# A change to a kernel

A Trainium2 kernel in raw Bass. Each change is traced through the code before it is run; then its result is given, and at the end why.

## The inputs

From the reference program:

~~~python
D_MODEL = 1024
BATCH = 1
SEQ = 256
DEPTH = 1
DEC_BATCH = 8
DEC_SEQ = 16
PAST_LEN = 256
CHUNK = 64
D_MIX = D_MODEL
GDN_HEADS = 4
GDN_HEAD_DIM = 128
GDN_WIDTH = GDN_HEADS * GDN_HEAD_DIM
QKV_CONV_WIDTH = 4
CONF_WIDTH = D_MIX - GDN_WIDTH
DW_CONV_WIDTH = 31
N_EXPERTS = 32
TOP_K = 4
D_EXPERT = 1024
SWIGLU_LIMIT = 7.0
SWIGLU_ALPHA = 1.702
MOE_BLOCK = 128
RMS_EPS = 1e-6
LN_EPS = 1e-5
L2_EPS = 1e-6
QKV_COLS = 3 * GDN_WIDTH
Z_COLS = GDN_WIDTH
BETA_COLS = GDN_HEADS
DECAY_COLS = GDN_HEADS
GLU_COLS = 2 * CONF_WIDTH
D_IN_PROJ = QKV_COLS + Z_COLS + BETA_COLS + DECAY_COLS + GLU_COLS
SPLITS = (QKV_COLS, QKV_COLS + Z_COLS, QKV_COLS + Z_COLS + BETA_COLS,
          QKV_COLS + Z_COLS + BETA_COLS + DECAY_COLS)
kernel_name = "hymba_gdn_conformer_moe_stream_step"
_drawn_inputs = setup_inputs
def setup_inputs(seed: int = 0) -> dict:
    key = jax.random.key(seed)
    ks = jax.random.split(key, 32)
    f32 = jnp.float32
    nrm = lambda k, shape, s: jax.random.normal(k, shape, f32) * s
    dt = jnp.exp(jax.random.uniform(ks[10], (DEPTH, GDN_HEADS), f32, np.log(1e-3), np.log(1e-1)))
    return {
        "x_prompt": nrm(ks[0], (BATCH, SEQ, D_MODEL), 1.0),
        "x_sample": nrm(ks[1], (DEC_BATCH, DEC_SEQ, D_MODEL), 1.0),
        "state_gdn": nrm(ks[2], (DEPTH, DEC_BATCH, GDN_HEADS, GDN_HEAD_DIM, GDN_HEAD_DIM), 0.1),
        "state_qkv_conv": nrm(ks[3], (DEPTH, DEC_BATCH, QKV_CONV_WIDTH - 1, QKV_COLS), 1.0),
        "state_dwconv": nrm(ks[4], (DEPTH, DEC_BATCH, DW_CONV_WIDTH - 1, CONF_WIDTH), 0.5),
        "norm_mix_g": 1.0 + nrm(ks[5], (DEPTH, D_MODEL), 0.02),
        "w_in": nrm(ks[6], (DEPTH, D_MODEL, D_IN_PROJ), D_MODEL ** -0.5),
        "w_conv_qkv": nrm(ks[7], (DEPTH, QKV_CONV_WIDTH, QKV_COLS), QKV_CONV_WIDTH ** -0.5),
        "a_log": jnp.log(jax.random.uniform(ks[8], (DEPTH, GDN_HEADS), f32, 1.0, 16.0)),
        "dt_bias": dt + jnp.log(-jnp.expm1(-dt)),
        "w_onorm": 1.0 + nrm(ks[9], (DEPTH, GDN_HEAD_DIM), 0.02),
        "b_glu": nrm(ks[11], (DEPTH, GLU_COLS), 0.02),
        "w_dw": nrm(ks[12], (DEPTH, DW_CONV_WIDTH, CONF_WIDTH), DW_CONV_WIDTH ** -0.5),
        "b_dw": nrm(ks[13], (DEPTH, CONF_WIDTH), 0.02),
        "ln_g": 1.0 + nrm(ks[14], (DEPTH, CONF_WIDTH), 0.02),
        "ln_b": nrm(ks[15], (DEPTH, CONF_WIDTH), 0.02),
        "w_out": nrm(ks[16], (DEPTH, D_MIX, D_MODEL), D_MIX ** -0.5),
        "norm_ffn_g": 1.0 + nrm(ks[17], (DEPTH, D_MODEL), 0.02),
        "w_router": nrm(ks[18], (DEPTH, D_MODEL, N_EXPERTS), D_MODEL ** -0.5),
        "b_router": nrm(ks[19], (DEPTH, N_EXPERTS), 0.01),
        "w_gate_up": nrm(ks[20], (DEPTH, N_EXPERTS, D_MODEL, 2 * D_EXPERT), D_MODEL ** -0.5),
        "b_gate_up": nrm(ks[21], (DEPTH, N_EXPERTS, 2 * D_EXPERT), 0.01),
        "w_down": nrm(ks[22], (DEPTH, N_EXPERTS, D_EXPERT, D_MODEL), D_EXPERT ** -0.5),
        "b_down": nrm(ks[23], (DEPTH, N_EXPERTS, D_MODEL), 0.01),
        "norm_final_g": 1.0 + nrm(ks[24], (D_MODEL,), 0.02),
    }
def setup_inputs(seed=0):
    import zlib
    import numpy as np
    out = dict(_drawn_inputs(seed))
    spreads = {}
    factors = {'b_gate_up': 8.0, 'b_down': 8.0, 'norm_final_g': 2.842}
    for name, (base, spread) in spreads.items():
        noise = np.random.default_rng([zlib.crc32(name.encode()), seed]).standard_normal(out[name].shape)
        drawn = base * np.exp(spread * noise) if base else spread * noise
        out[name] = __import__('jax').numpy.asarray(drawn.astype(out[name].dtype))
    for name, factor in factors.items():
        out[name] = (out[name] * factor).astype(out[name].dtype)
    return out
~~~

## The kernel

This version passes the check below. Parts that the changes do not touch are left out, as marked.

~~~python
from contextlib import ExitStack
import numpy as np
import concourse.bass as bass
from concourse import mybir
F32 = mybir.dt.float32
BF16 = mybir.dt.bfloat16
I32 = mybir.dt.int32
U32 = mybir.dt.uint32
ALU = mybir.AluOpType
ACT = mybir.ActivationFunctionType
AX_X = mybir.AxisListType.X
P = 128
D = 1024
KD = D // P
NT = 3
T = NT * P
TP = 256
NB, TS = 8, 16
H = 4
QW, DW = 4, 31
QC, CC = 12, 4
# ... lines 22 to 24 left out
NE, TOPK = 32, 4
F = 1024
BLK = 64
NX = (T * TOPK) // (BLK + 1)
NSLOT = 12
SLOT = 2 * F
RMS_EPS, LN_EPS, L2_EPS = 1e-6, 1e-5, 1e-6
LIMIT, ALPHA = 7.0, 1.702
NPAIR = NE // 2
# ... lines 34 to 41 left out
X_IOTA, X_BLK, X_SEL = 0, 64, 64 + NB
NXC = 64 + NB + NE + 1
# ... lines 44 to 49 left out
class Count:
    def __init__(self, sem):
        self.sem, self.n = sem, 0
    def inc(self, ins):
        self.n += 1
        ins.then_inc(self.sem, 1)
        return self.n
# ... lines 57 to 64 stand in the diff
        def sem(name):
            return ctx.enter_context(nc.semaphore(name))
        ring = sb("ring", [P, NSLOT * SLOT])
        mats = sb("mats", [P, (len(MATS) + 1) * P])
        cst = sb("cst", [P, NXC])
        par = sb("par", [P, NPARAM])
        win = sb("win", [P, 2 * KD * 512])
        hT = sb("hT", [P, KD * T])
        xt = sb("xt", [P, NT * D])
        qkvc = sb("qkvc", [P, QC * T])
        zs = sb("zs", [P, CC * T])
        cb = sb("cb", [P, CC * T])
# ... lines 77 to 80 left out
        gates_t = sb("gates_t", [P, 12 * 17])
        epst = sb("epst", [P, 12])
        bank = [ctx.enter_context(nc.psum_tensor(f"bank{i}", [P, 512], F32))[:, :] for i in range(8)]
        def mat(name):
            return mats[:, M[name] * P:(M[name] + 1) * P]
# ... lines 86 to 89 left out
        at = [0]
# ... lines 91 to 96 left out
        eg_ = scratch(T * H)
# ... lines 98 to 128 left out
        hq = cb[:, CC * NB * 30:CC * NB * 30 + QC * NB * 3].rearrange("p (c b j) -> p c b j", c=QC, b=NB)
        xt3 = xt[:].rearrange("p (n d) -> p n d", n=NT)
        gcol = [gates_t[:, 12 * i:12 * i + 12] for i in range(15)]
        (y_, ab_, e1_, l1_, bl_, beta, g_, gc, ec, bec, ed, ea, bk, rq, rk) = gcol
# ... lines 133 to 151 stand in the diff
        sm = [0]
        def srow(n):
            sm[0] += n
            assert sm[0] <= CC * T
            return small[:, sm[0] - n:sm[0]]
        wr = ust[:, 0:KD * NE].rearrange("p (k e) -> p k e", k=KD)
        lg = srow(NT * NE).rearrange("p (n e) -> p n e", n=NT)
# ... lines 159 to 193 stand in the diff
        s_ba_in, s_xt, s_gff, s_wr = sem("ba_in"), sem("x_in"), sem("gffn_in"), sem("router_in")
# ... lines 195 to 198 left out
        s_proj, s_evac = sem("proj_ready"), sem("proj_taken")
# ... lines 200 to 212 left out
        s_qg, s_t1, s_t1e = sem("q_decayed"), sem("stream_terms"), sem("stream_terms_taken")
# ... lines 214 to 242 stand in the diff
        s_ones, s_up, s_tap0, s_prd, s_padd = (sem(x) for x in (
# ... lines 244 to 246 left out
        JOBS = [("ga", 0), ("ga", 1), ("gb", 0), ("gb", 1), ("ga", 2), ("ga", 3), ("gb", 2), ("gb", 3)] + \
# ... lines 248 to 254 left out
        TILES = range(NT)
# ... lines 256 to 262 left out
                LT_AT[l_, n_] = k_
# ... lines 264 to 270 stand in the diff
        k_only = [flat(vb_, 0), flat(vb_, 1), flat(vb_, 2), flat(kd_, 0), flat(kd_, 1), flat(kbe_, 0), flat(kbe_, 1),
                  flat(kd_, 2)]
        added = [qkvc[:, NT * D + 512 * i:NT * D + 512 * (i + 1)] for i in range(3)]
        def put_u(engine, c, done):
            engine.tensor_tensor(ux3[:, c, DW - 1:US], zs3[:, c, 0:TP], oT3[:, c, 0:TP], ALU.mult).then_inc(done, 1)
            engine.tensor_tensor(ux3[:, c, US:].rearrange("p (b e) -> p b e", b=NB)[:, :, DW - 1:],
                                 zs3[:, c, TP:].rearrange("p (b t) -> p b t", b=NB),
                                 oT3[:, c, TP:].rearrange("p (b t) -> p b t", b=NB), ALU.mult).then_inc(done, 1)
        block = ctx.enter_context(nc.Block())
        @block.sync
        def _(sp):
            sp.dma_start(hT3, xT.rearrange("(k p) t -> p k t", p=P)).then_inc(s_xT, 16)
            def load_win(i):
                c = CHUNKS[i]
                if i >= 2:
                    sp.wait_ge(s_proj, 4 * (i - 1))
# ... lines 287 to 299 left out
            for j in range(3):
                rows = braw[NE * j:NE * (j + 1), :]
# ... lines 302 to 317 left out
            def load_expert(ld, e, value):
                for i, r in enumerate(range(NSLOT) if value else FIRST_ORDER):
# ... lines 320 to 322 left out
                    if not value and s == 0:
                        ld.wait_ge(s_s, NB + 2)
# ... lines 325 to 339 left out
            sp.wait_ge(s_tabs, 1)
            n_extra = sp.value_load(tab[0:1, NX:NX + 1], min_val=0, max_val=NX)
            with sp.Fori(0, NX) as i:
                with sp.If(i < n_extra):
# ... lines 344 to 350 stand in the diff
        def _(pool):
            order = Count(s_pool)
            def link(ins):
                pool.wait_ge(s_pool, order.inc(ins))
            pool.memset(mat("ones"), 1.0).then_inc(s_ones, 1)
# ... lines 356 to 361 left out
            for c in range(CC):
                pool.tensor_copy(ux3[:, c, US:].rearrange("p (b e) -> p b e", b=NB)[:, :, 0:DW - 1],
                                 hu[:, c]).then_inc(s_ext, 1)
# ... lines 365 to 376 stand in the diff
                put_u(pool, c, s_up)
            for k in range(N_PROD):
# ... lines 379 to 384 left out
                pool.tensor_tensor(cb3[:, c], cb3[:, c], prod[k % 3], ALU.add).then_inc(s_padd, 1)
            pool.wait_ge(s_tail, 4)
            for i in range(2):
                pool.wait_ge(s_padd, N_PROD - 1 + i)
                pool.tensor_tensor(cb3[:, 2 + i], cb3[:, 2 + i], tail[:, i], ALU.add).then_inc(s_padd, 1)
# ... lines 390 to 427 left out
            for b in range(NB):
                pool.tensor_tensor(smp4[:, b], smp4[:, b],
                                   tile4(eg_, 2)[:, :, TS * b + TS - 1:TS * b + TS].to_broadcast([P, H, P]),
                                   ALU.mult).then_inc(s_dec, 1)
            pool.wait_ge(s_v, NT)
# ... lines 433 to 477 stand in the diff
            act.dma_start(mats[:, P:len(MATS) * P], consts[:, P:len(MATS) * P]).then_inc(s_cst, 16)
            act.dma_start(cst[:], consts[:, len(MATS) * P:]).then_inc(s_cst, 16)
            act.dma_start(cb[:, 0:CC * NB * 30], hist_u).then_inc(s_hist, 16)
            act.dma_start(cb[:, CC * NB * 30:CC * NB * 30 + QC * NB * 3], hist_q).then_inc(s_hist, 16)
            act.dma_start(s_smp.rearrange("p (b v) -> p b v", v=P),
                          state_gdn.rearrange("b h k v -> k (b h) v")).then_inc(s_state, 16)
            for n in TILES:
                src = x_prompt[n * P:(n + 1) * P, :] if n < 2 else x_sample
                act.dma_start(xt3[:, n, :], src).then_inc(s_xt, 16)
# ... lines 487 to 491 left out
            act.activation(rB, bank[4][:, 0:T], ACT.Sqrt, bias=epst[:, 0:1], scale=1.0 / D).then_inc(s_rt, 1)
            act.wait_ge(s_par, 16)
            def evac(j):
                kind, c = JOBS[j]
# ... lines 496 to 536 left out
            for j in range(JQ, JQ + QC):
# ... lines 538 to 550 left out
                if j == JZ - 2:
                    act.wait_ge(s_cn, 1)
                    act.activation(nrm24, bank[5][:, 96:96 + 2 * NT * H], ACT.Sqrt, bias=epst[:, 2:3]).then_inc(s_nroot, 1)
            assert made[0] >= N_PROD
            act.wait_ge(s_cs, 1)
            act.activation(ec, bank[5][:, 32:44], ACT.Exp).then_inc(s_cse, 1)
            act.activation(ed, bank[5][:, 64:76], ACT.Exp).then_inc(s_cse, 1)
            act.activation(gc, bank[5][:, 32:44], ACT.Copy).then_inc(s_cse, 1)
# ... lines 559 to 562 left out
            def copy_heads(dst, src, cols, n):
# ... lines 564 to 570 stand in the diff
                act.activation(flat(eg_, n), bank[bk0], ACT.Exp).then_inc(s_gBc, 1)
                act.wait_ge(s_dif, H * (n + 1))
                act.activation(flat(x_, n), flat(x_, n), ACT.Exp).then_inc(s_dT, 1)
# ... lines 574 to 578 left out
            for n in TILES:
                act.wait_ge(s_tr, n + 1)
                act.activation(flat(d_, n), bank[2 * n], ACT.Copy).then_inc(s_d1, 1)
            for l, ns in levels():
                for n in ns:
                    act.wait_ge(s_x, LT_AT[l, n])
                    act.activation(flat(x_, n), bank[2 * n], ACT.Copy).then_inc(s_xs, 1)
# ... lines 586 to 606 left out
            def out_root(n):
# ... lines 608 to 612 left out
                act.activation(y_[:, 0:H], ea[:, 4:8], ACT.Sqrt, bias=epst[:, 0:1], scale=1.0 / P).then_inc(s_ort, 1)
            def second_norm(n):
                act.wait_ge(s_x2, 2 * (n + 1))
                act.activation(h23[:, n], xt3[:, n], ACT.Square, accum_out=ssq[:, n:n + 1]).then_inc(s_x2q, 1)
                act.wait_ge(s_x2q, n + 1)
                act.activation(rr[:, n:n + 1], ssq[:, n:n + 1], ACT.Sqrt, bias=epst[:, 0:1], scale=1.0 / D).then_inc(s_x2r, 1)
            v_new(0)
            for n in (1, 2):
                act.wait_ge(s_wt, n)
                act.activation(flat(x_, n), bank[4 * (n - 1)], ACT.Copy, scale=-1.0).then_inc(s_wte, 1)
            out_root(0)
            act.wait_ge(s_t1, 1)
            for i in range(2):
                act.activation(lt_[:, 512 * i:512 * (i + 1)], bank[5 + i], ACT.Copy).then_inc(s_t1e, 1)
# ... lines 627 to 630 left out
            out_root(2)
# ... lines 632 to 650 stand in the diff
                if b >= 3:
                    act.wait_ge(s_smp_done, b - 2)
                act.activation(added[b % 3], bank[STATE_BANK[b % 3]], ACT.Copy).then_inc(s_sev, 1)
# ... lines 654 to 694 stand in the diff
        @block.vector
        def _(dve):
            order = Count(s_dve)
            def link(ins):
                dve.wait_ge(s_dve, order.inc(ins))
# ... lines 700 to 704 left out
            def conv(src, wide, dst, tiles, taps, w, bias, last, first=0, shift=0):
# ... lines 706 to 713 left out
                for j in range(first, taps):
                    for i, (c, at_tap, out) in enumerate(chains):
                        if j == first:
                            ins = dve.tensor_scalar(out, at_tap(j), w(j, c), bias(c) if bias else None, ALU.mult,
                                                    ALU.add if bias else ALU.bypass)
                        else:
                            dve.wait_ge(s_dve, done[i])
                            ins = dve.scalar_tensor_tensor(out, at_tap(j), w(j, c), out, ALU.mult, ALU.add)
# ... lines 722 to 786 left out
                dve.tensor_tensor(tile4(e_, n), mat4("ident"), tile4(e_, n), ALU.subtract).then_inc(s_e1, 1)
# ... lines 788 to 840 left out
            for h in range(H):
                last = dve.scalar_tensor_tensor(s_prm[:, h * P:(h + 1) * P], s_prm[:, h * P:(h + 1) * P],
# ... lines 843 to 858 left out
            iota = cst[:, X_IOTA:X_IOTA + BLK]
            def choose(n):
# ... lines 861 to 863 left out
                dve.tensor_scalar(nv0[:, n:n + 1], v8[:, n, 0:1], -1.0, None, ALU.mult).then_inc(s_gx, 1)
# ... lines 865 to 867 left out
                for j in range(1, TOPK):
                    ins = dve.scalar_tensor_tensor(mall[:, n], iota[:, 0:NE], if8[:, n, j:j + 1], mall[:, n],
                                                   ALU.is_equal, ALU.add)
                    if j < TOPK - 1:
                        link(ins)
# ... lines 873 to 882 stand in the diff
            h_turned(2)
            choose(1)
            choose(2)
            dve.wait_ge(s_pp, 1)
            places = bank[6][:, 0:NT * NE].rearrange("p (n e) -> p n e", n=NT)
# ... lines 888 to 912 stand in the diff
                link(dve.tensor_copy(cumA, nxb))
# ... lines 914 to 921 left out
                link(dve.tensor_scalar(ex, ex, float(NE - 1), None, ALU.min))
                link(dve.tensor_tensor(cmpx, cmpx, nxb.unsqueeze(1).to_broadcast([P, NX, NE]), ALU.mult))
                link(dve.tensor_reduce(stx, cmpx, AX_X, ALU.add))
                link(dve.tensor_tensor(off64, iota[:, 0:NX], stx, ALU.subtract))
# ... lines 926 to 1004 stand in the diff
                   .then_inc(s_acc, 1)
        @block.tensor
        def _(pe):
# ... lines 1008 to 1092 left out
                    mm = pe.transpose(bank[2 * n][:, h * P:(h + 1) * P], tile4(e_, n)[:, h], mat("ident"))
# ... lines 1094 to 1187 left out
                    mm = pe.transpose(bank[7][:, h * P:(h + 1) * P], tile4(at_, n)[:, h], mat("ident"))
                mm.then_inc(s_ot, 1)
            def state_of(b):
                pe.wait_ge(s_km, b + 1)
                if b >= 3:
                    pe.wait_ge(s_sev, b - 2)
                for h in range(H):
                    hs = slice(h * P, (h + 1) * P)
                    mm = pe.matmul(bank[STATE_BANK[b % 3]][:, hs], k_only[b][:, hs], flat(kbe_, 2)[:, hs],
                                   start=True, stop=True)
                mm.then_inc(s_s, 1)
# ... lines 1199 to 1249 left out
            pe.wait_ge(s_x2, 4)
# ... lines 1251 to 1255 left out
            pe.wait_ge(s_x2, 6)
# ... lines 1257 to 1259 left out
            for b in range(2, 5):
                state_of(b)
            pe.wait_ge(s_m, NT)
            for n in range(NT + 1):
                for m in range(min(n + 1, NT)):
# ... lines 1265 to 1290 stand in the diff
                                   bparts[0:3 * NE, columns + a * 512:columns + (a + 1) * 512], start=True, stop=False,
                                   skip_group_check=True)
            def expert(x, item):
                pe.wait_ge(s_sel, item + 1)
                bias_rows(x, bank[0], 0, False)
                bias_rows(x, bank[1], F, False)
                for k in range(KD):
                    pe.wait_ge(s_w[SLOT_OF[k]], item * 16 + 16)
                    for half in range(2):
                        for a in range(2):
                            c = SLOT_OF[k] * SLOT + half * F + a * 512
                            mm = pe.matmul(bank[half][a * BLK:(a + 1) * BLK], xTe[:, k, x * BLK:(x + 1) * BLK],
# ... lines 1303 to 1308 stand in the diff
                mm.then_inc(s_att, 1)
            def down(x, item, first):
                if not first:
                    pe.wait_ge(s_yc, item)
                bias_rows(x, bank[7], 2 * F, False)
                pe.wait_ge(s_atr, item + 1)
                for k in range(KD):
                    if k % 2 == 0:
                        pe.wait_ge(s_w[KD + k // 2], item * 16 + 16)
                    for a in range(2):
                        c = (KD + k // 2) * SLOT + (k % 2) * D + a * 512
                        mm = pe.matmul(bank[7][a * BLK:(a + 1) * BLK], actT[:, (k % 4) * P + (k // 4) * BLK:][:, 0:BLK],
                                       ring[:, c:c + 512], start=False, stop=(k == KD - 1), skip_group_check=True)
# ... lines 1322 to 1349 stand in the diff
def shape_constants():
    j, i = np.arange(P)[:, None], np.arange(P)[None, :]
    same = (j // TS) == (i // TS)
    mats = {"ident": j == i, "ones": (j >= 0) & (i >= 0), "incl_p": i >= j, "incl_s": (i >= j) & same, "later_p": j > i,
# ... lines 1354 to 1363 left out
def kernel(x_prompt, x_sample, state_gdn, state_qkv_conv, state_dwconv, norm_mix_g, w_in, w_conv_qkv, a_log, dt_bias,
# ... lines 1365 to 1372 left out
    def rows(a):
        return np.broadcast_to(np.asarray(a).reshape(1, -1), (P, np.asarray(a).size))
# ... lines 1375 to 1389 left out
    ins = [nc.dram_tensor(f"in_{n}", arrays[n].shape, F32, kind="ExternalInput").ap() for n in INPUTS]
# ... lines 1391 to 1399 left out
~~~

## The check

Each version is built for the chip and then run in the instruction-level simulator with its race detector on. The run must end, and the outputs must be finite and agree with the reference within bounds. A version can fail by a data race, a semaphore race, a deadlock, NaN or inf, wrong values, a read of memory that it has not written, or a refusal by the build. The simulator fills memory that was never written with NaN and refuses most reads of bytes that still belong to an earlier tile.

## Change 1, to the kernel above

~~~diff
--- before.py
+++ after.py
@@ -57,8 +57,6 @@
 def stream_step(nc, xT, x_prompt, x_sample, state_gdn, hist_q, hist_u, params, consts, w_in, w_out, g_ffn,
                 g_final, w_router, w_gate_up, b_gate_up, w_down, b_down,
                 y_out, sp_out, ss_out, q_state_out, u_state_out):
-    h2_dram = nc.dram_tensor("h2_rows", (T, D), F32, kind="Internal").ap()
-    y_dram = nc.dram_tensor("expert_rows", ((NE + NX) * BLK, D), F32, kind="Internal").ap()
     with ExitStack() as ctx:
         def sb(name, shape, dt=F32):
             return ctx.enter_context(nc.sbuf_tensor(name, shape, dt))
@@ -133,19 +131,16 @@
         nrm24 = gates_t[:, 12 * 15:12 * 17]
         h2 = qkvc[:, 0:NT * D]
         h23 = h2.rearrange("p (n d) -> p n d", n=NT)
-        xg = qkvc[:, NT * D:NT * D + D]
-        actT = qkvc[:, NT * D + D:NT * D + D + 512]
         at2 = [0]
         def wscratch(n):
             at2[0] += n
             assert at2[0] <= 2 * KD * 512
             return win[:, at2[0] - n:at2[0]]
-        hitf = wscratch(NT * NE * BLK // 2)
-        hit = hitf.bitcast(BF16).rearrange("p (n e s) -> p n e s", n=NT, e=NE)
-        hitx = hitf.bitcast(BF16)[:, 0:NT * NX * BLK].rearrange("p (n i s) -> p n i s", n=NT, i=NX)
+        hp = wscratch(NT * P).rearrange("p (n s) -> p n s", n=NT)
+        hg = wscratch(NT * P).rearrange("p (n s) -> p n s", n=NT)
+        gT = [[wscratch(T) for _ in range(2)] for _ in range(2)]
         xTe = wscratch(KD * P).rearrange("p (k s) -> p k s", k=KD)
-        g_s, l_s, sg_b, t_s, a_s = (wscratch(512) for _ in range(5))
-        y_s = [wscratch(512) for _ in range(2)]
+        g_s, l_s, sg_b, t_s, a_s, actT, y_s = (wscratch(512) for _ in range(7))
         braw = ring[:, 10 * SLOT:10 * SLOT + 3 * F]
         bparts = mats[:, 3 * P:3 * P + 3 * F // 2].bitcast(BF16)
         small = oT[:, :]
@@ -159,35 +154,22 @@
         v8 = srow(NT * 8).rearrange("p (n j) -> p n j", n=NT)
         i8 = srow(NT * 8).rearrange("p (n j) -> p n j", n=NT)
         if8 = srow(NT * 8).rearrange("p (n j) -> p n j", n=NT)
-        gate = srow(NT * TOPK).rearrange("p (n j) -> p n j", n=NT)
+        gate = srow(NT * NE).rearrange("p (n e) -> p n e", n=NT)
         gsum = srow(NT)
         nv0 = srow(NT)
         mall = srow(NT * NE).rearrange("p (n e) -> p n e", n=NT)
         pos = srow(NE * NT).rearrange("p (e n) -> p e n", n=NT)
-        posj = srow(NT * TOPK).rearrange("p (n j) -> p n j", n=NT)
-        rowi = srow(NT * TOPK).bitcast(I32).rearrange("p (n j) -> p n j", n=NT)
         cntB = srow(NE)
         nxb = srow(NE)
         cumA, cumB = srow(NE), srow(NE)
         cmpx = cb[:, 0:NX * NE].rearrange("p (i e) -> p i e", i=NX)
         ex = srow(NX)
         stx = srow(NX)
-        movej = srow(NT * TOPK).rearrange("p (n j) -> p n j", n=NT)
-        pick, pick2 = (x.rearrange("p (n j e) -> p n j e", n=NT, j=TOPK) for x in (
-            cb[:, NX * NE:NX * NE + NT * TOPK * NE], hT[:, 0:NT * TOPK * NE]))
         off64 = srow(NX)
         tab = srow(NX + 1).bitcast(I32)
-        idxf = srow(NPAIR)
-        idx = srow(NPAIR).bitcast(I32)
-        idx_cur = srow(1).bitcast(I32)
-        idxxf = srow(NX)
-        idxx = srow(NX).bitcast(I32)
-        posx = srow(NT * NX).rearrange("p (n i) -> p n i", n=NT)
-        item_pos = hT[:, 0:NX * NE].rearrange("p (i e) -> p i e", i=NX)
+        pcur = srow(NT)
         ssq = epst[:, 4:4 + NT]
-        tokf = srow(NT)
         sel_sb = srow(BLK).bitcast(BF16).rearrange("p (x s) -> p x s", x=2)
-        tok2 = srow(NT).bitcast(BF16).rearrange("p (n c) -> p n c", n=NT)
         rr = epst[:, 8:8 + NT]
         s_xT, s_cst, s_par, s_hist, s_state = (sem(x) for x in ("xT_in", "consts_in", "params_in", "hist_in", "state_in"))
         s_win = [sem(f"win_in{i}") for i in range(2)]
@@ -214,29 +196,27 @@
         s_o, s_osq, s_ort, s_on = sem("o_ready"), sem("o_squared"), sem("o_root"), sem("o_normed")
         s_ot, s_oTd = sem("o_turned"), sem("oT_ready")
         s_s, s_sd, s_km = sem("state_ready"), sem("state_taken"), sem("k_masked")
-        s_mix, s_x2, s_x2q, s_x2r, s_h2, s_h2st = (sem(x) for x in (
-            "mix_ready", "x2_ready", "x2_squared", "x2_root", "h2_ready", "h2_stored"))
+        s_mix, s_x2, s_x2q, s_x2r, s_h2 = (sem(x) for x in (
+            "mix_ready", "x2_ready", "x2_squared", "x2_root", "h2_ready"))
         s_h2t, s_h2te = sem("h2_turned"), sem("h2T_ready")
         s_lg, s_gx, s_ge = sem("logits_ready"), sem("gate_max"), sem("gate_exp")
-        s_m, s_pp, s_hit, s_id, s_idx = (sem(x) for x in (
-            "mask_ready", "places_ready", "hits_ready", "index_sums", "index_ready"))
+        s_m, s_pp, s_hp, s_hg = sem("mask_ready"), sem("places_ready"), sem("row_hits_ready"), sem("gate_hits_ready")
         s_tabs = sem("tables_ready")
         s_w = [sem(f"w_landed{i}") for i in range(NSLOT)]
         s_wu = sem("w_used")
-        s_icur, s_gat, s_xgt, s_xte = sem("index_cur"), sem("gathered"), sem("rows_turned"), sem("rowsT_ready")
+        s_xgt, s_xte = sem("rows_gathered"), sem("rowsT_ready")
+        s_gt, s_gtc, s_cmb, s_add = sem("gates_turned"), sem("gatesT_ready"), sem("rows_combined"), sem("rows_added")
         s_sel, s_gu, s_g, s_sig, s_act = (sem(x) for x in ("sel_ready", "gu_ready", "gate_clamped", "sig_ready", "act_ready"))
         s_att, s_atr, s_dn, s_yc = sem("act_turned"), sem("actT_ready"), sem("down_ready"), sem("y_copied")
-        s_ys = [sem(f"y_stored{i}") for i in range(2)]
-        s_hito, s_ido, s_idxo = sem("hits_extra"), sem("index_sums_extra"), sem("index_extra")
-        s_yg, s_acc = [sem(f"y_gathered{i}") for i in range(NT)], sem("y_ready")
+        s_acc = sem("y_ready")
+        s_pc = sem("places_extra")
         s_fin = sem("final_squared")
         s_frt = sem("final_root")
         s_stq = sem("states_out")
         s_yout = sem("y_out_stored")
         s_qsq = sem("qk_squared")
         s_cn, s_edk, s_bsplit = sem("lengths_squared"), sem("edges_scaled"), sem("bias_split")
-        s_zero, s_zeroed, s_row = sem("zeros_set"), sem("zero_rows_stored"), sem("rows_known")
-        s_go = sem("gather_may_go")
+        s_zero = sem("zeros_set")
         s_lin = sem("linear_ready")
         s_dve, s_pool = sem("vector_order"), sem("pool_order")
         s_dec, s_sev, s_smp_done = sem("states_decayed"), sem("state_gain_taken"), sem("sample_states_done")
@@ -264,7 +244,7 @@
         N_STEPS = k_
         OUT_BANK = ((0, 4), (5, 6), (0, 4))
         LOGIT_BANK = (5, 6, 0)
-        STATE_BANK = (1, 3, 4)
+        STATE_BANK = (1, 3, 7)
         def halves(x, l, which):
             return x.rearrange("p (g two s) -> p g two s", two=2, s=1 << l)[:, :, which]
         smp4 = s_smp.rearrange("p (b h v) -> p b h v", b=NB, h=H)
@@ -344,7 +324,7 @@
                     ei = sp.value_load(tab[0:1, bass.ds(i, 1)], min_val=0, max_val=NE - 1)
                     load_expert(sp, ei, lambda s: i * NSLOT + (NE - 1) * NSLOT + s + 1)
             for n in TILES:
-                sp.wait_ge(s_acc, 2 * n + 2)
+                sp.wait_ge(s_acc, n + 1)
                 sp.dma_start(y_out[n * P:(n + 1) * P, :], xt3[:, n, :]).then_inc(s_yout, 16)
             sp.wait_ge(s_yout, 16 * NT)
         @block.gpsimd
@@ -365,12 +345,6 @@
             for c in range(QC):
                 pool.tensor_copy(qx3[:, c, QS:].rearrange("p (b e) -> p b e", b=NB)[:, :, 0:QW - 1],
                                  hq[:, c]).then_inc(s_ext, 1)
-            pool.memset(eg_[:, 0:D], 0.0).then_inc(s_zero, 1)
-            pool.wait_ge(s_zero, 1)
-            pool.wait_ge(s_proj, 2)
-            for i in range(0, NX * BLK, P):
-                m = min(P, NX * BLK - i)
-                pool.dma_start(y_dram[NE * BLK + i:NE * BLK + i + m, :], eg_[0:m, 0:D]).then_inc(s_zeroed, 16)
             pool.wait_ge(s_ext, 2 + CC + QC)
             for c in (2, 3):
                 pool.wait_ge(s_evac, CC + c + 1)
@@ -433,45 +407,18 @@
             for b in range(NB):
                 pool.tensor_scalar(k_only[b], flat(kd_, 2), cst[:, X_BLK + b:X_BLK + b + 1], None,
                                    ALU.mult).then_inc(s_km, 1)
+            pool.wait_ge(s_mix, 2 * NT)
+            for x in range(2):
+                for a in range(2):
+                    pool.memset(gT[x][a], 0.0).then_inc(s_zero, 1)
             pool.wait_ge(s_dec, NB)
             for b in range(NB):
                 pool.wait_ge(s_sev, b + 1)
                 pool.tensor_tensor(smp4[:, b], smp4[:, b], added[b % 3].rearrange("p (h v) -> p h v", h=H),
                                    ALU.add).then_inc(s_smp_done, 1)
-            pool.wait_ge(s_h2st, 16 * NT)
-            pool.wait_ge(s_idx, 1)
-            def gather(p, first):
-                if not first:
-                    pool.wait_ge(s_xgt, p)
-                pool.tensor_copy(idx_cur, idx[:, bass.ds(p, 1)]).then_inc(s_icur, 1)
-                pool.wait_ge(s_icur, p + 1)
-                pool.sem_inc(s_go, 1)
-                pool.indirect_dma_start(xg, None, h2_dram, bass.IndirectOffsetOnAxis(idx_cur, 0)).then_inc(s_gat, 16)
-            gather(0, True)
             pool.wait_ge(s_smp_done, NB)
             pool.dma_start(ss_out.rearrange("b h k v -> k (b h) v"),
                            s_smp.rearrange("p (b v) -> p b v", v=P)).then_inc(s_ssout, 16)
-            pool.wait_ge(s_idx, 2)
-            with pool.Fori(1, NPAIR) as p:
-                gather(p, False)
-            pool.wait_ge(s_idxo, 1)
-            n_extra = pool.value_load(tab[0:1, NX:NX + 1], min_val=0, max_val=NX)
-            with pool.Fori(0, NX) as i:
-                with pool.If(i < n_extra):
-                    pool.wait_ge(s_xgt, i + NPAIR)
-                    pool.tensor_copy(idx_cur[0:BLK], idxx[0:BLK, bass.ds(i, 1)]).then_inc(s_icur, 1)
-                    pool.wait_ge(s_icur, i + (NPAIR + 1))
-                    pool.sem_inc(s_go, 1)
-                    pool.indirect_dma_start(xg[0:BLK], None, h2_dram,
-                                            bass.IndirectOffsetOnAxis(idx_cur[0:BLK], 0)).then_inc(s_gat, 16)
-            pool.wait_ge(s_row, 1)
-            pool.wait_ge(s_ys[1], 32 * NPAIR)
-            pool.wait_ge(s_ys[0], n_extra * 32 + 32 * NPAIR)
-            pool.sem_inc(s_go, 1)
-            for n in TILES:
-                for j in range(TOPK):
-                    pool.indirect_dma_start(ring[:, (n * TOPK + j) * D:(n * TOPK + j + 1) * D], None, y_dram,
-                                            bass.IndirectOffsetOnAxis(rowi[:, n, j:j + 1], 0)).then_inc(s_yg[n], 16)
         @block.scalar
         def _(act):
             act.dma_start(par[:], params).then_inc(s_par, 16)
@@ -564,7 +511,6 @@
                 for h in range(H):
                     act.activation(dst[:, h], src[:, h * P:(h + 1) * P], ACT.Copy, scale=cols[:, H * n + h:H * n + h + 1])\
                        .then_inc(s_vke, 1)
-            act.wait_ge(s_zeroed, 16 * (-(-NX * BLK // P)))
             for n in TILES:
                 bk0 = 4 * (n % 2)
                 act.wait_ge(s_a1, n + 1)
@@ -632,19 +578,13 @@
             act.wait_ge(s_stq, 32)
             act.dma_start(wr, w_router.rearrange("(k p) e -> p k e", p=P)).then_inc(s_wr, 16)
             second_norm(1)
-            def h_stored(n):
-                act.wait_ge(s_h2, n + 1)
-                act.dma_start(h2_dram[n * P:(n + 1) * P, :], h23[:, n, :]).then_inc(s_h2st, 16)
             def h_first(n):
                 act.wait_ge(s_h2t, 2 * n + 1)
                 act.activation(hT3[:, 0:4, n * P:(n + 1) * P], bank[2].rearrange("p (k t) -> p k t", k=4),
                                ACT.Copy).then_inc(s_h2te, 1)
-            h_stored(0)
             h_first(0)
-            h_stored(1)
             second_norm(2)
             h_first(1)
-            h_stored(2)
             h_first(2)
             for b in range(NB):
                 act.wait_ge(s_s, 3 + b)
@@ -654,41 +594,44 @@
             act.dma_start(gff[:, :], g_final.partition_broadcast(P)).then_inc(s_gfin, 16)
             act.wait_ge(s_gx, NT)
             for n in TILES:
-                act.activation(gate[:, n], v8[:, n, 0:TOPK], ACT.Exp, bias=nv0[:, n:n + 1],
-                               accum_out=gsum[:, n:n + 1]).then_inc(s_ge, 1)
-            def rows_t(turned):
-                act.wait_ge(s_xgt, turned)
+                act.activation(gate[:, n], lg[:, n], ACT.Exp, bias=nv0[:, n:n + 1]).then_inc(s_ge, 1)
+            def gates_t(item, x):
+                act.wait_ge(s_gt, item + 1)
+                for a in range(2):
+                    act.activation(gT[x][a][a * BLK:(a + 1) * BLK], bank[6][a * BLK:(a + 1) * BLK, 0:T], ACT.Copy)\
+                       .then_inc(s_gtc, 1)
+            def rows_t(call):
+                act.wait_ge(s_xgt, call + 1)
                 act.activation(xTe[:, 4:8, :], bank[5].rearrange("p (k s) -> p k s", k=4), ACT.Copy).then_inc(s_xte, 1)
             def sigmoid(item):
                 act.wait_ge(s_g, item + 1)
                 act.activation(sg_b, g_s, ACT.Sigmoid, scale=ALPHA).then_inc(s_sig, 1)
-            def rows_out(item, x, row):
+            def rows_out(item):
                 act.wait_ge(s_dn, item + 1)
-                act.activation(y_s[x], bank[7], ACT.Copy).then_inc(s_yc, 1)
-                act.wait_ge(s_yc, item + 1)
-                for a in range(2):
-                    act.dma_start(y_dram[bass.ds(row, BLK), a * 512:(a + 1) * 512],
-                                  y_s[x][a * BLK:(a + 1) * BLK]).then_inc(s_ys[x], 16)
-            def pair(p, first):
-                rows_t(p + 1)
+                act.activation(y_s, bank[7], ACT.Copy).then_inc(s_yc, 1)
+            def pair(p, last):
                 for x in range(2):
+                    gates_t(2 * p + x, x)
                     sigmoid(2 * p + x)
-                    if not first:
-                        act.wait_ge(s_ys[x], 32 * p)
-                    rows_out(2 * p + x, x, p * (2 * BLK) + x * BLK)
-            pair(0, True)
-            with act.Fori(1, NPAIR) as p:
+                    if x == 1 and not last:
+                        rows_t(p + 1)
+                    rows_out(2 * p + x)
+            rows_t(0)
+            act.wait_ge(s_zero, 4)
+            pair(0, False)
+            with act.Fori(1, NPAIR - 1) as p:
                 pair(p, False)
+            pair(NPAIR - 1, True)
             act.wait_ge(s_tabs, 1)
             n_extra = act.value_load(tab[0:1, NX:NX + 1], min_val=0, max_val=NX)
             with act.Fori(0, NX) as i:
                 with act.If(i < n_extra):
-                    rows_t(i + (NPAIR + 1))
+                    rows_t(i + NPAIR)
+                    gates_t(i + NE, 0)
                     sigmoid(i + NE)
-                    act.wait_ge(s_ys[0], i * 32 + 32 * NPAIR)
-                    rows_out(i + NE, 0, i * BLK + NE * BLK)
+                    rows_out(i + NE)
+            act.wait_ge(s_add, n_extra * 6 + 6 * NE)
             for n in TILES:
-                act.wait_ge(s_acc, 2 * n + 1)
                 act.activation(h23[:, n], xt3[:, n], ACT.Square, accum_out=ssq[:, n:n + 1]).then_inc(s_fin, 1)
                 act.wait_ge(s_fin, n + 1)
                 act.activation(rr[:, n:n + 1], ssq[:, n:n + 1], ACT.Sqrt, bias=epst[:, 0:1], scale=1.0 / D).then_inc(s_frt, 1)
@@ -873,10 +816,6 @@
                     else:
                         ins.then_inc(s_m, 1)
             residual(2)
-            for n in TILES:
-                order.inc(dve.memset(tok2[:, n, 0:1], float(P * n)))
-                order.inc(dve.tensor_copy(tok2[:, n, 1:2], cst[:, X_SEL + NE:X_SEL + NE + 1]))
-            dve.wait_ge(s_dve, order.n)
             h_turned(1)
             h_rows(2)
             choose(0)
@@ -888,25 +827,26 @@
             pos_n = pos.rearrange("p e n -> p n e")
             link(dve.scalar_tensor_tensor(pos_n, places, 1.0, mall, ALU.add, ALU.mult))
             link(dve.tensor_scalar(pos_n, pos_n, -1.0, None, ALU.add))
-            dve.tensor_tensor(hit[:, :, 0:2], pos_n[:, :, 0:2].unsqueeze(3).to_broadcast([P, NT, 2, BLK]),
-                              iota.unsqueeze(1).unsqueeze(1).to_broadcast([P, NT, 2, BLK]), ALU.is_equal).then_inc(s_hit, 1)
+            def row_hits(p):
+                dve.tensor_tensor(hp.rearrange("p n (x s) -> p n x s", x=2),
+                                  pos_n[:, :, bass.ds(2 * p, 2)].unsqueeze(3).to_broadcast([P, NT, 2, BLK]),
+                                  iota.unsqueeze(1).unsqueeze(1).to_broadcast([P, NT, 2, BLK]), ALU.is_equal).then_inc(s_hp, 1)
+            iota2 = iota.unsqueeze(1).to_broadcast([P, 2, BLK])
+            def gate_hits(place, e):
+                for n in TILES:
+                    dve.tensor_scalar(hg[:, n].rearrange("p (a s) -> p a s", a=2), iota2, place(n),
+                                      gate[:, n, bass.ds(e, 1)], ALU.is_equal, ALU.mult).then_inc(s_hg, 1)
+            def place_of(e):
+                return lambda n: pos[:, bass.ds(e, 1), n]
+            row_hits(0)
             link(dve.tensor_copy(cntB, bank[6][:, NT * NE:(NT + 1) * NE]))
-            ids = bank[0][:, 0:2 * NPAIR].rearrange("p (q c) -> p q c", c=2)
-            def indices(part, q, r):
-                dve.wait_ge(s_id, part)
-                link(dve.tensor_copy(idxf[:, q:r], ids[:, q:r, 0]))
-                dve.tensor_tensor(idx[:, q:r], idxf[:, q:r], ids[:, q:r, 1], ALU.add).then_inc(s_idx, 1)
-            for n in TILES:
-                dve.tensor_tensor(hit[:, n, 2:], pos[:, 2:, n].unsqueeze(2).to_broadcast([P, NE - 2, BLK]),
-                                  iota.unsqueeze(1).to_broadcast([P, NE - 2, BLK]), ALU.is_equal).then_inc(s_hit, 1)
-                if n == 0:
-                    indices(1, 0, 1)
-            indices(2, 1, NPAIR)
+            dve.wait_ge(s_ge, NT)
+            link(dve.tensor_tensor(gate, gate, mall, ALU.mult))
+            link(dve.tensor_reduce(gsum, gate, AX_X, ALU.add))
+            link(dve.reciprocal(gsum, gsum))
+            link(dve.tensor_tensor(gate, gate, gsum.unsqueeze(2).to_broadcast([P, NT, NE]), ALU.mult))
+            gate_hits(place_of(0), 0)
             def tables():
-                dve.wait_ge(s_ge, NT)
-                link(dve.reciprocal(gsum, gsum))
-                for n in TILES:
-                    link(dve.tensor_scalar(gate[:, n], gate[:, n], gsum[:, n:n + 1], None, ALU.mult))
                 link(dve.tensor_scalar(nxb, cntB, float(BLK), None, ALU.is_gt))
                 for b in range(2, T // BLK):
                     link(dve.scalar_tensor_tensor(nxb, cntB, float(BLK * b), nxb, ALU.is_gt, ALU.add))
@@ -926,79 +866,84 @@
                 link(dve.tensor_scalar(off64, off64, 1.0, float(BLK), ALU.add, ALU.mult))
                 link(dve.tensor_copy(tab[:, 0:NX], ex))
                 dve.tensor_copy(tab[:, NX:NX + 1], a[:, NE - 1:NE]).then_inc(s_tabs, 1)
-                link(dve.tensor_tensor(b, a, nxb, ALU.subtract))
-                link(dve.tensor_tensor(b, b, iota[:, 0:NE], ALU.subtract))
-                link(dve.tensor_scalar(b, b, float(NE - 1), float(BLK), ALU.add, ALU.mult))
-                four = [P, NT, TOPK, NE]
-                link(dve.tensor_tensor(pick, iota[:, 0:NE].unsqueeze(1).unsqueeze(1).to_broadcast(four),
-                                       if8[:, :, 0:TOPK].unsqueeze(3).to_broadcast(four), ALU.is_equal))
-                link(dve.tensor_tensor(pick2, pick, pos.rearrange("p e n -> p n e").unsqueeze(2).to_broadcast(four),
-                                       ALU.mult))
-                link(dve.tensor_reduce(posj, pick2, AX_X, ALU.add))
-                link(dve.tensor_tensor(pick2, pick, b.unsqueeze(1).unsqueeze(1).to_broadcast(four), ALU.mult))
-                link(dve.tensor_reduce(movej, pick2, AX_X, ALU.add))
-                link(dve.scalar_tensor_tensor(movej, posj, float(BLK), movej, ALU.is_ge, ALU.mult))
-                link(dve.tensor_tensor(posj, posj, movej, ALU.add))
-                dve.scalar_tensor_tensor(rowi, if8[:, :, 0:TOPK], float(BLK), posj, ALU.mult, ALU.add).then_inc(s_row, 1)
-            def item_slots():
-                link(dve.tensor_tensor(cmpx, iota[:, 0:NE].unsqueeze(1).to_broadcast([P, NX, NE]),
-                                       ex.unsqueeze(2).to_broadcast([P, NX, NE]), ALU.is_equal))
-                for n in TILES:
-                    link(dve.tensor_tensor(item_pos, cmpx, pos[:, :, n].unsqueeze(1).to_broadcast([P, NX, NE]), ALU.mult))
-                    link(dve.tensor_reduce(posx[:, n], item_pos, AX_X, ALU.add))
-                    link(dve.tensor_tensor(posx[:, n], posx[:, n], off64, ALU.subtract))
-                    dve.tensor_tensor(hitx[:, n], posx[:, n].unsqueeze(2).to_broadcast([P, NX, BLK]),
-                                      iota.unsqueeze(1).to_broadcast([P, NX, BLK]), ALU.is_equal).then_inc(s_hito, 1)
-            def rows_t(turned):
-                dve.wait_ge(s_xgt, turned)
+            def rows_t(call):
+                dve.wait_ge(s_xgt, call + 1)
                 dve.tensor_copy(xTe[:, 0:4, :], bank[4].rearrange("p (k s) -> p k s", k=4)).then_inc(s_xte, 1)
             def select(x, e):
                 dve.tensor_scalar(sel_sb[0:3 * NE, x], mat("ones")[0:3 * NE, 0:BLK],
                                   cst[0:3 * NE, bass.ds(e + X_SEL, 1)], None, ALU.mult).then_inc(s_sel, 1)
-            def expert(item):
+            def add(m, o):
+                n, a = divmod(o, 2)
+                dve.wait_ge(s_cmb, m * 6 + (o + 1))
+                dve.tensor_tensor(xt3[:, n, a * 512:(a + 1) * 512], xt3[:, n, a * 512:(a + 1) * 512], bank[2 + o % 2],
+                                  ALU.add).then_inc(s_add, 1)
+            def clamp(item):
                 dve.wait_ge(s_gu, item + 1)
                 dve.tensor_scalar(g_s, bank[0], LIMIT, None, ALU.min).then_inc(s_g, 1)
                 dve.tensor_scalar(l_s, bank[1], -LIMIT, LIMIT, ALU.max, ALU.min).then_inc(s_lin, 1)
+            def swiglu(item):
                 dve.wait_ge(s_sig, item + 1)
                 dve.wait_ge(s_g, item + 1)
                 dve.tensor_tensor(t_s, g_s, sg_b, ALU.mult).then_inc(s_lin, 1)
                 dve.wait_ge(s_lin, item * 2 + 2)
                 dve.scalar_tensor_tensor(a_s, l_s, 1.0, t_s, ALU.add, ALU.mult).then_inc(s_act, 1)
+            def turned(item):
                 dve.wait_ge(s_att, item + 1)
                 dve.tensor_copy(actT, bank[6]).then_inc(s_atr, 1)
-            def pair(p, between=None):
-                rows_t(p + 1)
+            def pair(p, first, last, between=None):
                 for x in range(2):
-                    select(x, 2 * p + x)
-                for x in range(2):
-                    expert(2 * p + x)
+                    item = 2 * p + x
+                    alone = first and x == 0
+                    if not (last and x == 1):
+                        if not alone:
+                            dve.wait_ge(s_dn, item)
+                        select(1 - x, item + 1)
+                        dve.wait_ge(s_gt, item + 1)
+                        gate_hits(place_of(item + 1), item + 1)
+                    if x == 0 and not last:
+                        dve.wait_ge(s_xgt, p + 1)
+                        row_hits(p + 1)
+                    clamp(item)
+                    if not alone:
+                        add(item - 1, 0)
+                    swiglu(item)
+                    if not alone:
+                        add(item - 1, 1)
+                    if x == 1 and not last:
+                        rows_t(p + 1)
+                    turned(item)
+                    if not alone:
+                        for o in range(2, 6):
+                            add(item - 1, o)
                     if x == 0 and between:
                         between()
-            pair(0, tables)
-            pair(1, item_slots)
-            dve.wait_ge(s_ido, 1)
-            ids_x = bank[2][0:BLK, 0:2 * NX].rearrange("p (i c) -> p i c", c=2)
-            link(dve.tensor_copy(idxxf[0:BLK], ids_x[:, :, 0]))
-            dve.tensor_tensor(idxx[0:BLK], idxxf[0:BLK], ids_x[:, :, 1], ALU.add).then_inc(s_idxo, 1)
-            with dve.Fori(2, NPAIR) as p:
-                pair(p)
+            rows_t(0)
+            select(0, 0)
+            pair(0, True, False, tables)
+            with dve.Fori(1, NPAIR - 1) as p:
+                pair(p, False, False)
+            pair(NPAIR - 1, False, True)
+            for o in range(6):
+                add(NE - 1, o)
             n_extra = dve.value_load(tab[0:1, NX:NX + 1], min_val=0, max_val=NX)
             with dve.Fori(0, NX) as i:
                 with dve.If(i < n_extra):
                     e = dve.value_load(tab[0:1, bass.ds(i, 1)], min_val=0, max_val=NE - 1)
-                    rows_t(i + (NPAIR + 1))
+                    dve.tensor_scalar(pcur, pos[:, bass.ds(e, 1), :].rearrange("p a n -> p (a n)"),
+                                      off64[:, bass.ds(i, 1)], None, ALU.subtract).then_inc(s_pc, 1)
+                    dve.wait_ge(s_pc, i + 1)
+                    dve.tensor_tensor(hp[:, :, 0:BLK], pcur.unsqueeze(2).to_broadcast([P, NT, BLK]),
+                                      iota.unsqueeze(1).to_broadcast([P, NT, BLK]), ALU.is_equal).then_inc(s_hp, 1)
+                    gate_hits(lambda n: pcur[:, n:n + 1], e)
                     select(0, e)
-                    expert(i + NE)
+                    rows_t(i + NPAIR)
+                    clamp(i + NE)
+                    swiglu(i + NE)
+                    turned(i + NE)
+                    for o in range(6):
+                        add(i + NE, o)
             dve.wait_ge(s_gfin, 16)
             for n in TILES:
-                dve.wait_ge(s_yg[n], 16 * TOPK)
-                for j in range(TOPK):
-                    row = ring[:, (n * TOPK + j) * D:(n * TOPK + j + 1) * D]
-                    ins = dve.scalar_tensor_tensor(xt3[:, n], row, gate[:, n, j:j + 1], xt3[:, n], ALU.mult, ALU.add)
-                    if j < TOPK - 1:
-                        link(ins)
-                    else:
-                        ins.then_inc(s_acc, 1)
                 dve.wait_ge(s_frt, n + 1)
                 link(dve.reciprocal(rr[:, n:n + 1], rr[:, n:n + 1]))
                 dve.scalar_tensor_tensor(xt3[:, n], xt3[:, n], rr[:, n:n + 1], gff[:, :], ALU.mult, ALU.mult)\
@@ -1265,26 +1210,27 @@
                     mm = pe.matmul(bank[6][:, n * NE:(n + 1) * NE], mat("strict" if m == n else "ones"), mall[:, m],
                                    start=(m == 0), stop=(m == min(n, NT - 1)))
             mm.then_inc(s_pp, 1)
-            state_of(5)
-            def slot_ids(q):
+            for b in range(5, NB):
+                state_of(b)
+            def rows(call, width):
+                pe.wait_ge(s_hp, call + 1)
+                for k in range(KD):
+                    for n in TILES:
+                        mm = pe.matmul(bank[4 + k // 4][:, (k % 4) * P:(k % 4) * P + width],
+                                       h23[:, n, k * P:(k + 1) * P], hp[:, n, 0:width], start=(n == 0), stop=(n == NT - 1))
+                mm.then_inc(s_xgt, 1)
+            def turn_gates(item):
+                pe.wait_ge(s_hg, item * NT + NT)
                 for n in TILES:
-                    mm = pe.matmul(bank[0][:, 2 * q:2 * q + 2], hit[:, n, 2 * q:2 * q + 2, :].rearrange("p e s -> p (e s)"),
-                                   tok2[:, n, :], start=(n == 0), stop=(n == NT - 1))
-                return mm
-            pe.wait_ge(s_hit, 1)
-            slot_ids(0).then_inc(s_id, 1)
-            state_of(6)
-            state_of(7)
-            pe.wait_ge(s_hit, 1 + NT)
-            for q in range(1, NPAIR):
-                mm = slot_ids(q)
-            mm.then_inc(s_id, 1)
-            def turn_rows(item):
-                pe.wait_ge(s_gat, item * 16 + 16)
-                for k in range(KD):
-                    mm = pe.transpose(bank[4 + k // 4][:, (k % 4) * P:(k % 4 + 1) * P], xg[:, k * P:(k + 1) * P], mat("ident"))
-                mm.then_inc(s_xgt, 1)
-                pe.wait_ge(s_xte, item * 2 + 2)
+                    mm = pe.transpose(bank[6][:, n * P:(n + 1) * P], hg[:, n], mat("ident"))
+                mm.then_inc(s_gt, 1)
+            def combine(m, o, x, free):
+                n, a = divmod(o, 2)
+                if o == 0:
+                    pe.wait_ge(s_yc, m + 1)
+                if not free:
+                    pe.wait_ge(s_add, m * 6 + (o - 1))
+                pe.matmul(bank[2 + o % 2], gT[x][a][:, n * P:(n + 1) * P], y_s, start=True, stop=True).then_inc(s_cmb, 1)
             def bias_rows(x, out, columns, close):
                 for a in range(2):
                     mm = pe.matmul(out[a * BLK:(a + 1) * BLK], sel_sb[0:3 * NE, x, :],
@@ -1303,6 +1249,8 @@
                                            ring[:, c:c + 512], start=False, stop=(k == KD - 1), skip_group_check=True)
                     mm.then_inc(s_wu, 1)
                 pe.drain().then_inc(s_gu, 1)
+            def turn_act(item):
+                pe.wait_ge(s_gtc, item * 2 + 2)
                 pe.wait_ge(s_act, item + 1)
                 for j in range(4):
                     mm = pe.transpose(bank[6][:, j * P:(j + 1) * P], a_s[:, j * P:(j + 1) * P], mat("ident"))
@@ -1322,28 +1270,46 @@
                     if k % 2 == 1:
                         mm.then_inc(s_wu, 1)
                 pe.drain().then_inc(s_dn, 1)
-            def pair(p, first):
-                turn_rows(p)
+            def pair(p, first, last):
                 for x in range(2):
-                    expert(x, 2 * p + x)
-                    down(x, 2 * p + x, first and x == 0)
-            pair(0, True)
-            pair(1, False)
-            pe.wait_ge(s_hito, NT)
-            for i in range(NX):
-                for n in TILES:
-                    mm = pe.matmul(bank[2][0:BLK, 2 * i:2 * i + 2], hitx[:, n, i, :], tok2[:, n, :],
-                                   start=(n == 0), stop=(n == NT - 1))
-            mm.then_inc(s_ido, 1)
-            with pe.Fori(2, NPAIR) as p:
-                pair(p, False)
+                    item = 2 * p + x
+                    alone = first and x == 0
+                    if not alone:
+                        pe.wait_ge(s_atr, item)
+                    turn_gates(item)
+                    if x == 0:
+                        pe.wait_ge(s_xte, p * 2 + 2)
+                    expert(x, item)
+                    if not alone:
+                        for o in range(2):
+                            combine(item - 1, o, 1 - x, first and x == 1)
+                    if x == 1 and not last:
+                        rows(p + 1, P)
+                    turn_act(item)
+                    if not alone:
+                        for o in range(2, 6):
+                            combine(item - 1, o, 1 - x, False)
+                    down(x, item, alone)
+            rows(0, P)
+            pe.wait_ge(s_sev, NB)
+            pair(0, True, False)
+            with pe.Fori(1, NPAIR - 1) as p:
+                pair(p, False, False)
+            pair(NPAIR - 1, False, True)
+            for o in range(6):
+                combine(NE - 1, o, 1, False)
             pe.wait_ge(s_tabs, 1)
             n_extra = pe.value_load(tab[0:1, NX:NX + 1], min_val=0, max_val=NX)
             with pe.Fori(0, NX) as i:
                 with pe.If(i < n_extra):
-                    turn_rows(i + NPAIR)
+                    rows(i + NPAIR, BLK)
+                    turn_gates(i + NE)
+                    pe.wait_ge(s_xte, i * 2 + (NPAIR * 2 + 2))
                     expert(0, i + NE)
+                    turn_act(i + NE)
                     down(0, i + NE, False)
+                    for o in range(6):
+                        combine(i + NE, o, 0, False)
 INPUTS = ["xT", "x_prompt", "x_sample", "state_gdn", "hist_q", "hist_u", "params", "consts", "w_in", "w_out", "g_ffn",
           "g_final", "w_router", "w_gate_up", "b_gate_up", "w_down", "b_down"]
 OUTPUTS = {"y": (T, D), "sp": (H, P, P), "ss": (NB, H, P, P), "q_state": (P, QC * 9 * 3), "u_state": (P, CC * 9 * 30)}
~~~

### Trace

1. Hunks in order.
   - DRAM scratch `h2_dram` and `y_dram` are removed.
   - `win` scratch is repacked with `hp, hg, gT, xTe`, seven 512-column buffers including `actT`, and one `y_s`.
   - `small` gets a wide `gate` and `pcur`, and loses the index rows.
   - Semaphores are exchanged. `STATE_BANK` goes from (1,3,4) to (1,3,7).
   - SP waits `s_acc` at n+1.
   - Pool drops the zero stores and gathers, and memsets `gT`.
   - ACT drops the h2 stores, exponentiates all of `lg`, and copies gates and y.
   - DVE builds one-hots and adds into `xt3`.
   - PE gathers by matmul (banks 4, 5), turns gates (bank 6) and combines (banks 2, 3).

2. Space. `win`: 384+384+4·384+1024+7·512 = 6912 of 8192. `small`: lg 96, v8/i8/if8 72, gate 96, gsum and nv0 6, mall 96, pos 96, cntB/nxb/cum 128, ex/stx/off64 69, tab 24, pcur 3, sel 64, total 750 of 1536. Both asserts hold.

3. Does Pool overwrite `win` while w_out is still read? It waits `s_mix, 2 * NT`, the completion of the output projection. All `s_km` increments and `k_only` writes precede this wait, and the state additions follow it, so it holds back nothing the mix visibly needs. DVE writes `hp` only after `s_pp`, later in PE order than the mix.

4. Bank 7 for state 2. `state_of(2)` follows unseen lines 1257-1259, and right after the states comes `pe.wait_ge(s_m, NT)`. `s_m` needs `choose(2)`, hence tile 2's logits, so those were issued before `state_of(2)`. They need hT, so any transpose bank was already evacuated. The o transposes in bank 7 were consumed before the mix. State 5 in bank 7 is cleared by `pe.wait_ge(s_sev, NB)` ahead of `pair(0)`, which also covers banks 1 and 3.

5. `rows(0)` writes banks 4 and 5. Bank 5 held tile 0's logits, and bank 4 an output that `residual` reads. Both readers precede `row_hits(0)` on DVE, and `s_hp` orders them. State 2's old use of bank 4 is gone. Each k group runs its three n matmuls before the next start flag, so clearing the bank's bits destroys no open group. PE has already taken all h2 for its transposes.

6. Gates. ACT waits `s_gx, NT`, writes exp(lg-max) and increments `s_ge` three times. DVE waits 3, masks by `mall`, reduces, inverts and scales, each linked. `pos` is -1 for unselected tokens, so no slot matches. Two fp32 [P,1] scalars share a dtype, as the Trainium skill's page on DVE scalar operands requires. `cntB` is read from bank 6 before `gate_hits`, so `turn_gates(0)`, waiting `s_hg` 3, cannot race it.

7. Does the combine give the right rows? `y_s` row a·64+s holds slot s, column half a. `gT[x][a]` is nonzero only in partitions a·64 to a·64+63, and the rest is Pool's zeros. ACT waits `s_zero, 4` before its first write, and PE reaches the buffers through `s_gtc`. The product is therefore gate times row, half a. Idle slots give finite biases times zero.

8. Item 0. PE: turn_gates(0), `s_xte` 2, expert, turn_act (`s_gtc` 2, `s_act` 1), down. DVE: select(1,1), `s_gt` 1, hits for 1, `s_xgt` 1, row_hits(1), clamp, swiglu, turned, tables. ACT: gates, sigmoid, y. No circular wait.

9. Item 1. PE combines (0, o=0,1) with free banks after `s_yc` 1. Then come rows(1) on `s_hp` 2, turn_act, and combine o=2 on `s_add` 1, up to o=5 on 4. DVE adds o=0 before swiglu and o=1 after it, then rows_t(1) and turned, then o=2..5. Could o=4 block? It needs add 2, which follows `turned(1)`, whose `s_att` PE incremented earlier. It proceeds.

10. Middle, p=5, item 10. Combine(9, o=0) waits `s_add` 53, i.e. add(8, 4). o=1 waits 54, add(8, 5). DVE made both after `turned(9)`. `add(9, 0)` waits `s_cmb` 55, and through PE's own wait it is ordered behind add(8,0), so the same-engine read of `xt3` has a semaphore chain. The DRAIN warning is thereby met.

11. Reuse of buffers.
    - `sel_sb[1-x]` is overwritten after `s_dn` reaches item.
    - `hg` after `s_gt`; `hp` after `s_xgt`.
    - `xTe` after DVE saw `s_gu` for item 2p+1; ACT gets the same through `s_g`.
    - `gT[x]` after `s_gt` of item, which PE issues after combine(item-2).
    - `y_s` after `s_dn`, behind combine(item-1).
    - `actT` after `s_att`, behind down(item-1). Bank 6 after `s_atr` and `s_gtc`.
    - Banks 0 and 1: DVE's clamps precede `s_atr`.

12. Last pair. Item 31 skips select, hits and rows on every engine: `s_sel` 32, `s_hg` 96, `s_hp` 16, `s_xte` 32. ACT's `last` omits rows_t too. Combine(31) uses gT[1], adds reach 192.

13. Extras, i=0. `s_hp` 17 serves rows(16), `s_xte` target 34 matches calls 0..16, `s_hg` is 99, and `s_pc` 1 protects `pcur`. The previous `hp`, `hg`, `xTe` and `sel_sb[0]` readers are finished by waits already made. Columns 64..127 of banks 4 and 5 are old but written. Place minus `off64` is the extra block's slot. i=1 repeats one higher. DVE loads `tab` after many waits on its later instructions.

14. Removed waits. `s_h2` on ACT guarded the g_final load over `gff`. `h_first(2)` waits `s_h2t` 5, which PE gives only after tile 2's h2, so the guard remains. `h23` is overwritten at the end after `s_add` reaches n_extra·6+192, beyond every `rows`. SP's `s_acc` n+1 matches one increment per tile. The `s_zeroed` wait leaves together with its stores. Where `s_bsplit` is waited for is in omitted lines, and no changed line removes such a wait.

15. Weighing. No fault was found in counts, banks or arithmetic. The riskiest new access is the combine's double-banked 2/3 with the accumulated `xt3`, closed by `pe.wait_ge(s_add, m * 6 + (o - 1))`. Remaining doubt lies in unseen lines and in dynamic operands at build. The forecast is a pass.

Verdict before the run: it passes the check (chance of passing: 83 in 100).

### Result

The version passed the check.

## Why change 1 passed

A near version failed with a data race:

~~~text
RaceCondition: Serialization hazard (Pool instruction with Q7 core 4 writing SBUF partitions 64-79 then Pool instruction with Q7 core 0 writing SBUF partitions 64-79): the earlier instruction is Pool instruction #145 and engine Pool is only synchronized with Pool instructions through #128 when the current instruction issues; two Q7 cores both reading, or both writing, the same 16 SBUF partitions at the same time can corrupt data and hang the Pool engine (seen on trn2 hardware). Make the Pool engine wait for the earlier instruction's completion before it issues the current one.
Earlier instruction:
[cut]
~~~

From that version to this one:

~~~diff
--- before.py
+++ after.py
@@ -245,5 +245,5 @@
         OUT_BANK = ((0, 4), (5, 6), (0, 4))
         LOGIT_BANK = (5, 6, 0)
-        STATE_BANK = (1, 3, 4)
+        STATE_BANK = (1, 3, 7)
         def halves(x, l, which):
             return x.rearrange("p (g two s) -> p g two s", two=2, s=1 << l)[:, :, which]
@@ -411,5 +411,5 @@
             for x in range(2):
                 for a in range(2):
-                    pool.memset(gT[x][a][(1 - a) * BLK:(2 - a) * BLK], 0.0).then_inc(s_zero, 1)
+                    pool.memset(gT[x][a], 0.0).then_inc(s_zero, 1)
             pool.wait_ge(s_dec, NB)
             for b in range(NB):
@@ -1292,4 +1292,5 @@
                     down(x, item, alone)
             rows(0, P)
+            pe.wait_ge(s_sev, NB)
             pair(0, True, False)
             with pe.Fori(1, NPAIR - 1) as p:
~~~

The easiest place to break was the new Pool zeroing of `gT`. The near version wrote `gT[x][a][(1 - a) * BLK:(2 - a) * BLK]`. With a=0 that operand starts at partition 64. The Q7 cores of a Pool compute instruction are counted from the operand's start partition, so core 0 writes 64-79 there. The message pairs this with core 4 of an earlier instruction, #145, on the same partitions. That one starts at partition 0, likely one of the last `k_only[b]` writes, since the message as cut does not name it. Pool was synchronized only through #128. `pool.wait_ge(s_mix, 2 * NT)` waits for other engines' work and did not cover #145.

The passing line, `pool.memset(gT[x][a], 0.0)`, starts at partition 0. Core 4 writes 64-79 in it, as in the full-width instruction before it, so no two cores share 16 partitions. The deciding rule, on two cores writing one 16-partition group without a completion wait, comes from the message. The GPSIMD skill page supports its basis: consecutive Pool instructions are no barrier between cores.

The full memset also zeroes the half that ACT later fills. `act.wait_ge(s_zero, 4)` orders ACT's writes after all four memsets. A chip run is not run.

The trace in hindsight. The forecast was right. Its reasons are incomplete: step 3 examines the Pool memsets only for buffer reuse and Pool's position behind `s_mix`. It never asks which Q7 core serves which partitions next to the `k_only` writes, although that is where the near version broke. Step 8 does close the zeros through `s_zero`, 4. Step 15 ranks the combine as riskiest; its recounted waits hold: 53 and 54 before combines of item 9, 55 on `s_cmb`, 192 adds before the extras. Steps 4 and 14 lean partly on left-out lines (the o transposes' readers, `s_bsplit`). The pass settles in the simulator the stated doubts about unseen lines and dynamic operands at build.

To carry over. When a change adds a Pool compute instruction on a partition slice, compare its start partition with its unsynchronized Pool neighbours: a different start gives the same 16 partitions to another Q7 core, and a wait on other engines' work need not cover the earlier Pool instruction.
